# A change to a kernel

A Trainium2 kernel in Tile for eight cores. Each change is traced through the code before it is run; then its result is given, and at the end why.

## The inputs

From the reference program:

~~~python
D_MODEL = 1024
BATCH = 1
SEQ = 512
DEPTH = 1
SSM_HEADS = 16
SSM_HEAD_DIM = 64
SSM_WIDTH = SSM_HEADS * SSM_HEAD_DIM
SSM_GROUPS = 2
SSM_STATE = 128
SSM_CONV = 4
SSM_CHUNK = 256
SSM_CONV_WIDTH = SSM_WIDTH + 2 * SSM_GROUPS * SSM_STATE
MLA_HEADS = 8
MLA_Q_RANK = 384
MLA_KV_RANK = 256
MLA_NOPE_DIM = 128
MLA_ROPE_DIM = 64
MLA_V_DIM = 128
MLA_WIDTH = MLA_HEADS * MLA_V_DIM
MIX_WIDTH = SSM_WIDTH + MLA_WIDTH
ATTN_BLOCK = 128
ROPE_THETA = 10000.0
IN_SPLITS = (SSM_WIDTH, SSM_CONV_WIDTH, SSM_HEADS, MLA_Q_RANK, MLA_KV_RANK, MLA_ROPE_DIM)
IN_WIDTH = sum(IN_SPLITS)
PEER_HEADS = 8
PEER_N_KEYS = 128
PEER_N_EXPERTS = PEER_N_KEYS ** 2
PEER_HALF_DIM = 128
PEER_TOPK = 16
PEER_TOKEN_BLOCK = 128
DEEPNORM_ALPHA = (2.0 * DEPTH) ** 0.25
DEEPNORM_BETA = (8.0 * DEPTH) ** -0.25
NORM_EPS = 1e-5
kernel_name = 'hybrid_ssd_mla_peer_block'
~~~

The reference program's inputs, by name, type and shape, before any split over the cores:

~~~text
x: bfloat16 [1, 512, 1024]
ln_in_g: bfloat16 [1024]
ln_in_b: bfloat16 [1024]
w_in: bfloat16 [1, 1024, 3280]
conv_w: bfloat16 [1, 4, 1536]
conv_b: bfloat16 [1, 1536]
dt_bias: bfloat16 [1, 16]
a_log: bfloat16 [1, 16]
d_skip: bfloat16 [1, 16]
ssm_norm_g: bfloat16 [1, 1024]
q_norm_g: bfloat16 [1, 384]
w_q_b: bfloat16 [1, 384, 1536]
kv_norm_g: bfloat16 [1, 256]
w_kv_b: bfloat16 [1, 256, 2048]
w_out: bfloat16 [1, 2048, 1024]
ln_mix_g: bfloat16 [1, 1024]
ln_mix_b: bfloat16 [1, 1024]
w_query: bfloat16 [1, 1024, 2048]
sub_keys: bfloat16 [1, 8, 2, 128, 128]
u_table: bfloat16 [1, 16384, 1024]
v_table: bfloat16 [1, 16384, 1024]
ln_ffn_g: bfloat16 [1, 1024]
ln_ffn_b: bfloat16 [1, 1024]
~~~

## The kernel

This version passes the check below. Parts that the changes do not touch are left out, as marked.

~~~python
import numpy as np
from concourse import mybir
import concourse.bass as bass
from concourse.libnrt import PhysicalAddress, get_dma_mask_from_physical, logical_to_physical_core_id
AL = mybir.AluOpType
AF = mybir.ActivationFunctionType
F32, F16, BF, I32 = mybir.dt.float32, mybir.dt.float16, mybir.dt.bfloat16, mybir.dt.int32
X = mybir.AxisListType.X
G8 = [list(range(8))]
ALPHA = 2.0 ** 0.25
EPS = 1e-5
def input_shard_spec():
    ax = ("core_a", "core_b", "hbm")
    return {
        "x": (None, ax, None), "u_table": (None, ax, None), "v_table": (None, ax, None),
        "w_q_b": (None, None, ax), "w_kv_b": (None, None, ax),
        "a_log": (None, ax), "d_skip": (None, ax),
        "w_query": (None, None, ax), "sub_keys": (None, ax, None, None, None),
    }
def tables():
    import ml_dtypes
    f16 = np.zeros((128, 520), np.float16)
# ... lines 23 to 32 left out
    f32[:, 128:256] = np.broadcast_to(np.arange(128, dtype=np.int32)[None, :], (128, 128)).view(np.float32)
    half = 32
    inv = (10000.0 ** (-np.arange(half, dtype=np.float64) / half))
    ang = np.arange(512, dtype=np.float64)[None, :] * inv[:, None]
    cs = np.concatenate([np.cos(ang), np.cos(ang), -np.sin(ang), np.sin(ang)], 0).astype(np.float16)
    it = np.repeat(np.arange(128, dtype=np.float16), 16)
    it = np.broadcast_to(it[None, :], (128, 2048)).copy()
    bf = np.zeros((128, 512), np.float32)
    bf[:, 0:128] = p == f
# ... lines 42 to 51 left out
def kernel(tc, ins, outs):
    nc = tc.nc
    V_, S_, T_, P_ = nc.vector, nc.scalar, nc.tensor, nc.gpsimd
# ... lines 55 to 64 left out
    with tc.sbuf_pool(name="big", bufs=1) as pool, tc.sbuf_pool(name="sm", bufs=1) as sm, \
            tc.psum_pool(name="ps", bufs=1) as psp:
        def T(name, shape, dt, off):
            return pool.tile(shape, dt, name=name, offset=off)
        def ps(shape=(128, 512), dt=F32, tag="m"):
            return psp.tile(list(shape), dt, name="ps_" + tag, tag=tag, bufs={"m": 4, "pj": 3, "s": 1}[tag])
        xt = T("xt", [64, 1024], BF, 40960)
        ht = T("ht", [64, 1024], F16, 43008)
        hx = [T(f"hx{h}", [128, 8, 256], F16, 57344 + 4096 * h) for h in range(2)]
        wm = T("wm", [128, 8, 512], BF, 65536)
        wl = T("wl", [128, 8, 720], BF, 73728)
        UT = T("UT", [128, 8, 8, 256], BF, 0)
        Wo = T("Wo", [128, 16, 1024], BF, 86016)
        C0 = 118784
        c16 = sm.tile([128, 520], F16, name="c16t")
        c32 = sm.tile([128, 256], F32, name="c32t")
        rows = sm.tile([13, 128], BF, name="rows")
        rowc = sm.tile([8, 128], BF, name="rowc")
        cbr = sm.tile([128, 256], BF, name="cbr")
        half = sm.tile([128, 512], BF, name="half")
        rowa = sm.tile([16, 128], BF, name="rowa")
        rowb = sm.tile([16, 128], BF, name="rowb")
        hd = sm.tile([80, 4], BF, name="hd")
        selt = sm.tile([128, 66], F16, name="selt")
        skn = sm.tile([128, 2, 128], BF, name="skn")
        subkT = sm.tile([128, 256], BF, name="subkT")
        Wq = T("Wq", [128, 8, 256], BF, 78848)
        cbf = sm.tile([128, 256], BF, name="cbft")
        ones = sm.tile([128, 128], BF, name="ones")
        onek = sm.tile([128, 128], BF, name="onek")
        lnt = [sm.tile([128, 256], BF, name=f"ln{b}") for b in range(2)]
        wqb = T("wqb", [128, 3, 256], BF, 32768)
        wkb = T("wkb", [128, 2, 256], BF, 34304)
        cst = T("cst", [128, 512], F16, 35328)
        cso = sm.tile([128, 64], F16, name="cso")
        idb = sm.tile([128, 128], BF, name="idb")
        S_.dma_start(out=c16[:, 0:128], in_=d16[:, 0:128])
        w_in = i_["w_in"][0].rearrange("(k p) n -> p k n", p=128)
        nc.sync.dma_start(out=xt[:], in_=i_["x"][0])
        S_.dma_start(out=rowa[0:8, :], in_=i_["ln_in_g"].rearrange("(k p) -> k p", p=128))
# ... lines 105 to 115 left out
        aex = sm.tile([2, 1], F32, name="aex")
        P_.dma_start(out=hd[0:2, 1:2], in_=i_["a_log"].rearrange("o h -> h o"))
        P_.dma_start(out=rows[5:13, :], in_=i_["ssm_norm_g"].rearrange("o (k p) -> (o k) p", p=128))
        def load_wm(j, o):
            nc.sync.dma_start(out=wm[:, :, j * 128:(j + 1) * 128], in_=w_in[:, :, bass.ds(o, 128)])
        nc.sync.dma_start(out=cso[:], in_=dcs[:, bass.ds(pid * 64, 64)])
        load_wm(1, obc + 1024)
# ... lines 123 to 126 left out
        def gate(dst, src):
            V_.tensor_copy(dst, src)
# ... lines 129 to 132 left out
        def load_2(src):
            gate(wm[0:1, 0, 0:1], src[:, 0:1])
            load_wm(0, pid * 128 + 1024)
        def load_3(src):
            gate(wqb[0:1, 0, 0:1], src)
            nc.sync.dma_start(out=wqb[:, :, 0:192], in_=wq_)
            nc.sync.dma_start(out=wkb[:], in_=i_["w_kv_b"][0].rearrange("(k p) n -> p k n", p=128))
            nc.sync.dma_start(out=cst[:], in_=dcs[:, :])
            nc.sync.dma_start(out=cbf[:], in_=dbf[:, 256:512])
            nc.sync.dma_start(out=c16[:, 128:520], in_=d16[:, 128:520])
            load_wm(3, pid * 128)
        def load_4(src):
            gate(Wo[0:1, 8, 0:1], src)
            for a, b in ((8, 12), (12, 16), (0, 4), (4, 6)):
                nc.sync.dma_start(out=Wo[:, a:b, :], in_=wo[:, a:b, :])
            for j, n in enumerate(["ln_mix_g", "ln_mix_b"]):
                nc.sync.dma_start(out=rowb[8 * j:8 * j + 8, :], in_=i_[n].rearrange("o (k p) -> (o k) p", p=128))
        def load_5():
            for b, n in enumerate("gb"):
                for q in range(4):
                    nc.sync.dma_start(out=lnt[b][q * 32:(q + 1) * 32, :],
                                      in_=i_[f"ln_ffn_{n}"][0, q * 256:(q + 1) * 256].partition_broadcast(32))
        def load_u(ks):
            for i in ks:
                nc.sync.dma_start_transpose(out=UT[:, i], in_=u[i])
        id16, mask01 = c16[:, 0:128], c16[:, 128:256]
        idbf, onesbf, mnb = idb[:], ones[:], cbf[:, 0:128]
        pav, iot = c32[:, 0:128], c32[:, 128:256].bitcast(I32)
        selB, s4, selh = c16[0:66, 256:512], c16[0:66, 512:516], cbf[0:66, 128:256]
        NOS = mybir.DependencyInfo(mybir.DependencyClass.NoSync, mybir.DependencyReason.DATA)
        def table_after(name, *insts):
            t = S_.preload_act_table_set(name)
            for inst in insts:
                tc.add_manual_dep(t.ins, inst.ins.name, NOS, reason="table set")
        eps = sm.tile([128, 4], F32, name="eps")
# ... lines 168 to 171 left out
        def rsq_pool(dst, var):
            P_.tensor_scalar(out=dst, in0=var, scalar1=EPS, scalar2=None, op0=AL.add)
            P_.tensor_tensor(out=dst, in0=dst, in1=eps[:, 2:3], op=AL.pow)
        def rsq_act(dst, var, scale=1.0):
            S_.activation(dst, var, AF.Ln, bias=eps[:, 0:1], scale=scale)
            S_.activation(dst, dst, AF.Exp, scale=-0.5)
        def exch(pairs, kind):
            with tc.collective(replica_groups=G8, shared_outs=[d[:] for d, _, _ in pairs], sems=1) as cc:
                inc = 0
                for d, s, pat in pairs:
                    inc += cc.remote_dma_broadcast_einops(d[:], s, remote_sem=cc.sems[0], **{kind: pat})
                cc.wait_inc(cc.sems[0], inc, acquire=[d[:] for d, _, _ in pairs])
        def exch2(pairs, kind):
            with tc.collective(replica_groups=G8, shared_outs=[d[:] for d, _, _ in pairs], sems=len(pairs)) as cc:
                incs = [cc.remote_dma_broadcast_einops(d[:], a, remote_sem=cc.sems[n], **{kind: pat})
                        for n, (d, a, pat) in enumerate(pairs)]
                for n, (d, a, pat) in enumerate(pairs):
                    cc.wait_inc(cc.sems[n], incs[n], acquire=[d[:]])
# ... lines 190 to 194 left out
        D0 = L1 + 13312
        ah = T("ah", [66, 512], F16, D0 + 6144)
        st = sm.tile([64, 2, 6], F32, name="st")
        mv = sm.tile([64, 4], F32, name="mv")
        hdf = sm.tile([80, 4], F32, name="hdf")
        aneg = sm.tile([2, 1], F32, name="aneg")
        hTo = sm.tile([128, 8, 64], F16, name="hTo")
# ... lines 202 to 217 left out
        rt = T("rt", [64, 2, 512], F16, L1 + 5120)
        dv, dm = [T(n, [2, 512], F32, D0 + 2048 * i) for i, n in enumerate(["dv", "dm"])]
        acu = T("acu", [2, 512], F32, D0 + 7168)
        dec = T("dec", [128, 2, 1280], F16, A0 + 4096)
        M = T("M", [128, 2, 1280], F16, A0 + 9216)
        cbT = T("cbT", [128, 1280], F16, C0 + 10368)
        xdt = T("xdt", [128, 8, 64], F16, C0 + 12928)
        yS = T("yS", [128, 512], F16, C0 + 13952)
        yf = T("yf", [128, 512], F16, C0 + 14976)
        Pm = T("Pm", [128, 4, 512], F16, D0 + 17408)
        PT = T("PT", [128, 4, 512], F16, A0)
        yM = T("yM", [128, 512], F16, L1 + 9216)
        th = [T(f"th{k}", [128, 512], F32, D0 + 9216 + 2048 * k) for k in range(4)]
        sz = T("sz", [128, 512], F16, C0 + 9344)
        vec = sm.tile([128, 13], F32, name="vec")
        vecc = sm.tile([128, 8], F32, name="vecc")
        veca = sm.tile([128, 16], F32, name="veca")
        vecb = sm.tile([128, 16], F32, name="vecb")
        gbm = sm.tile([128, 2, 8, 64], F16, name="gbm")
        gS = sm.tile([128, 8, 64], F16, name="gS")
        ho = sm.tile([128, 8, 64], F16, name="ho")
        acT = sm.tile([128, 20], F32, name="acT")
        nac = sm.tile([128, 8], F32, name="nac")
        stat = sm.tile([128, 4, 4], F32, name="stat")
        SC = 192.0 ** -0.5
        off = [0, 512, 1024, 896]
        hk = lambda k: hx[k // 4][:, :, (k % 4) * 64:(k % 4 + 1) * 64]
        lk = lambda j: lg[:, :, j * 64:(j + 1) * 64]
        def rope(o, dst, tmp, cs):
            V_.tensor_tensor(out=tmp[:, 0, :], in0=o[0:64, :], in1=cs[0:64, :], op=AL.mult)
            V_.tensor_tensor(out=tmp[:, 1, :], in0=o[64:128, :], in1=cs[64:128, :], op=AL.mult)
            V_.tensor_tensor(out=dst[0:64, :], in0=tmp[:, 0, :], in1=tmp[:, 1, :], op=AL.add)
        ET = mybir.EngineType
        with tc.manual_schedule(engines={ET.PE, ET.DVE, ET.Activation, ET.SP}):
            grp_pe, half_v, half_s = T_.partition_id() // 4, (V_.partition_id() % 2) * 256, (S_.partition_id() % 2) * 256
            wps = ps(tag="s")
            for i in range(8):
                T_.matmul(wps[:], warm[:, 0:128], warm[:], start=True, stop=True)
            V_.bn_stats(st[:, 0, :], xt[:, 0:512])
            V_.tensor_copy(idb[:], id16)
            V_.bn_stats(st[:, 1, :], xt[:, 512:1024])
            V_.bn_aggr(mv[:, 0:2], st[:])
            S_.activation(mv[:, 2:3], mv[:, 1:2], AF.Ln, bias=eps[0:64, 0:1])
            S_.activation(mv[:, 2:3], mv[:, 2:3], AF.Exp, scale=-0.5)
            for b in range(2):
                V_.tensor_scalar(out=ht[:, b * 512:(b + 1) * 512], in0=xt[:, b * 512:(b + 1) * 512], scalar1=mv[:, 0:1],
                                 scalar2=mv[:, 2:3], op0=AL.subtract, op1=AL.mult)
            pt = [ps((128, 256), F16) for h in range(2)]
            for k in range(8):
                T_.transpose(pt[k // 4][:, (k % 4) * 64:(k % 4 + 1) * 64], ht[:, k * 128:(k + 1) * 128], id16[0:64, 0:64])
            rbf = ps((128, 16), BF)
            T_.transpose(rbf[:], rowa[:], idbf[0:16, 0:16])
            V_.tensor_copy(veca[:], rbf[:])
            for i in range(4):
                T_.matmul(wps[:], warm[:, 0:128], warm[:], start=True, stop=True)
            for k in range(8):
                if k < 4:
                    V_.tensor_scalar(out=hTo[:, k, :], in0=pt[0][:, k * 64:(k + 1) * 64], scalar1=veca[:, k:k + 1],
                                     scalar2=veca[:, 8 + k:9 + k], op0=AL.mult, op1=AL.add)
                else:
                    S_.activation(hTo[:, k, :], pt[1][:, (k - 4) * 64:(k - 3) * 64], AF.Identity, bias=veca[:, 8 + k:9 + k],
                                  scale=veca[:, k:k + 1])
            blk = tc.collective(replica_groups=G8, shared_outs=[hx[0][:], hx[1][:], lg[:], bcr[:], rM[:], rS[:]], sems=6)
            cc = blk.__enter__()
            incs = [cc.remote_dma_broadcast_einops(hx[h][:], hTo[:, 4 * h:4 * h + 4].rearrange("p d t -> p (d t)"),
                                                   remote_sem=cc.sems[h], repeat="R p f -> S p R f") for h in range(2)]
            for h in range(2):
                cc.wait_inc(cc.sems[h], incs[h], acquire=[hx[h][:]])
            load_2(hTo[0:1, 7, 0:3])
            V_.memset(lo[64:128, 5, :], 0.0)
            V_.memset(ones[:], 1.0)
            V_.memset(half[:], 0.5)
            V_.memset(onek[:], 1.0 / 1024)
            V_.memset(qp[64:128, :], 0.0)
            V_.memset(dm[:], 1.0)
            V_.memset(ah[:], 0.0)
            pl, pk, pt5 = ps((128, 3, 64)), ps((128, 2, 64)), ps((128, 64), tag="pj")
            for (c, r0, m) in ((656, 0, 64), (0, 64, 16)):
                for k in range(8):
                    T_.matmul(pt5[r0:r0 + m, :], wl[:, k, c:c + m], hTo[:, k, :], start=(k == 0), stop=(k == 7))
            for j in range(5):
                for k in range(8):
                    T_.matmul((pl[:, j, :] if j < 3 else pk[:, j - 3, :]), wl[:, k, 16 + j * 128:144 + j * 128], hTo[:, k, :], start=(k == 0), stop=(k == 7))
            V_.tensor_copy(hdf[64:80, 0:1], hd[64:80, 0:1])
            D_ = slice(64, 80)
            V_.tensor_scalar(out=dq[0][D_], in0=pt5[D_, :], scalar1=hdf[D_, 0:1], scalar2=None, op0=AL.add)
            S_.activation(dq[1][D_], dq[0][D_], AF.Abs)
            V_.tensor_tensor(out=kt[:, 0, :], in0=pt5[0:64, :], in1=cso[0:64, :], op=AL.mult)
            V_.tensor_tensor(out=kt[0:32, 1, :], in0=pt5[32:64, :], in1=cso[96:128, :], op=AL.mult)
            V_.tensor_tensor(out=kt[32:64, 1, :], in0=pt5[0:32, :], in1=cso[64:96, :], op=AL.mult)
            V_.tensor_tensor(out=lo[0:64, 5, :], in0=kt[:, 0, :], in1=kt[:, 1, :], op=AL.subtract)
            rbf = ps((128, 13), BF)
            T_.transpose(rbf[:], rows[:], idbf[0:13, 0:13])
            V_.tensor_copy(vec[:], rbf[:])
            rbf = ps((128, 8), BF)
            T_.transpose(rbf[:], rowc[:], idbf[0:8, 0:8])
            V_.tensor_scalar(out=vecc[:], in0=rbf[:], scalar1=0.5, scalar2=None, op0=AL.mult)
            for j in range(4, 8):
                V_.tensor_scalar(out=diag[:, j, :], in0=id16, scalar1=vecc[:, j:j + 1], scalar2=None, op0=AL.mult)
            S_.activation(dq[1][D_], dq[1][D_], AF.Exp, scale=-1.0)
            S_.activation(sql[:, 0:3], pl[:, 0:3, :], AF.Square, scale=384.0 ** -0.5)
            S_.activation(sql[:, 3:5], pk[:], AF.Square, scale=256.0 ** -0.5)
            V_.tensor_tensor(out=lo[:, 0:3], in0=pl[:], in1=vec[:, 0:3].unsqueeze(2).to_broadcast([128, 3, 64]), op=AL.mult)
            V_.tensor_tensor(out=lo[:, 3:5], in0=pk[:], in1=vec[:, 3:5].unsqueeze(2).to_broadcast([128, 2, 64]), op=AL.mult)
            pss = ps((128, 2, 64))
            for g, (a, b) in enumerate([(0, 3), (3, 5)]):
                for k in range(a, b):
                    T_.matmul(pss[:, g, :], onesbf, sql[:, k, :], start=(k == a), stop=(k == b - 1))
            S_.activation(rl[:], pss[:], AF.Ln, bias=eps[:, 0:1])
            S_.activation(dq[1][D_], dq[1][D_], AF.Ln, bias=eps[D_, 1:2])
            S_.activation(rl[:], rl[:], AF.Exp, scale=-0.5)
            V_.scalar_tensor_tensor(out=dq[2][D_], in0=dq[0][D_], scalar=0.0, in1=dq[1][D_], op0=AL.max, op1=AL.add)
            V_.tensor_copy(lo[D_, 5, :], dq[2][D_])
            V_.tensor_tensor(out=lo[96:112, 5, :], in0=dq[2][D_], in1=lo[D_, 5, :], op=AL.subtract)
            V_.tensor_tensor(out=lo[:, 0:3], in0=lo[:, 0:3], in1=rl[:, 0:1, :].to_broadcast([128, 3, 64]), op=AL.mult)
            V_.tensor_tensor(out=lo[:, 3:5], in0=lo[:, 3:5], in1=rl[:, 1:2, :].to_broadcast([128, 2, 64]), op=AL.mult)
            inc = cc.remote_dma_broadcast_einops(lg[:], lo[:].rearrange("p j t -> p (j t)"), remote_sem=cc.sems[2],
                                                 repeat="R p f -> S p R f")
            load_3(lo[0:1, 4, 0:1])
            S_.activation(aex[:], hd[0:2, 1:2], AF.Exp)
            S_.preload_act_table_set("exp_and_others")
            conv = {}
            def conv_in(j, cp, mid=None):
                o = ps(tag="pj")
                for k in range(8):
                    if k == 6 and mid:
                        mid()
                    T_.matmul(o[:], wm[:, k, j * 128:(j + 1) * 128], hk(k), start=(k == 0), stop=(k == 7))
                uu = T(f"u{j}", [128, 528], F16, C0 + j * 1056)
                V_.memset(uu[:, 0:3], 0.0)
                cp(uu[:, 3:515], o[:])
                conv[j] = uu
            def conv_taps(j, tag):
                o = ps(tag=tag)
                for t in range(4):
                    T_.matmul(o[:], diag[:, j * 4 + t, :], conv[j][:, t:t + 512], start=(t == 0), stop=False)
                T_.matmul(o[:], cbr[:, j * 128:(j + 1) * 128], half[:], start=False, stop=True)
                return o
            conv_in(1, S_.copy)
            obcp = conv_taps(1, "pj")
            S_.activation(th[1][:, 0:256], obcp[:, bass.ds(half_s, 256)], AF.Tanh)
            for j in range(4):
                V_.tensor_scalar(out=diag[:, j, :], in0=id16, scalar1=vecc[:, j:j + 1], scalar2=None, op0=AL.mult)
            V_.scalar_tensor_tensor(out=bco[:], in0=th[1][:, 0:256], scalar=1.0, in1=obcp[:, bass.ds(half_v, 256)], op0=AL.add, op1=AL.mult)
            inc3 = cc.remote_dma_broadcast_einops(bcr[:], bco[:], remote_sem=cc.sems[3], repeat="R p f -> S p R f")
            cc.wait_inc(cc.sems[2], inc, acquire=[lg[:]])
            cc.wait_inc(cc.sems[3], inc3, acquire=[bcr[:]])
            load_4(bco[0:1, 0:1])
            V_.tensor_copy(wqb[:, :, 192:224], wqb[:, :, 160:192])
            V_.tensor_copy(wqb[:, :, 224:256], wqb[:, :, 128:160])
            pd = ps((66, 512))
            conv_in(0, S_.copy, lambda: T_.matmul(pd[:], selt[:], lk(5), start=True, stop=True))
            V_.tensor_tensor_scan(acu[:], dm[:], pd[0:2, :], 0.0, AL.mult, AL.add)
            S_.copy(ah[64:66, :], pd[64:66, :])
            oq = ps()
            for k in range(3):
                T_.matmul(oq[:], wqb[:, k, 128:256], lk(k), start=(k == 0), stop=(k == 2))
            rope(oq, qp, rt, cst)
            okn = ps()
            for k in range(2):
                T_.matmul(okn[:], wkb[:, k, 0:128], lk(3 + k), start=(k == 0), stop=(k == 1))
            S_.copy(kn[:], okn[:])
            oqn = ps()
            for k in range(3):
                T_.matmul(oqn[:], wqb[:, k, 0:128], lk(k), start=(k == 0), stop=(k == 2))
            S_.copy(qn[:], oqn[:])
            ov = ps(tag="m")
            for R in range(8):
                for k in range(2):
                    T_.matmul(ov[(R % 2) * 64:(R % 2 + 1) * 64, (R // 2) * 128:(R // 2 + 1) * 128],
                              lg[:, R, (3 + k) * 64:(4 + k) * 64], wkb[:, k, 128:256], start=(k == 0), stop=(k == 1))
            S_.copy(Vt[:], ov[:].rearrange("p (a b) -> p a b", b=128))
            seg = {}
            def seg_in(e, js, tag):
                o = ps(tag=tag)
                c = 0
                for j in js:
                    w = 512 - 128 * j
                    T_.matmul(o[:, c:c + w], selB[:, e * 128:(e + 1) * 128], ah[:, j * 128:512], start=True, stop=False,
                              skip_group_check=True)
                    T_.matmul(o[:, c:c + 128], mnb, idbf, start=False, stop=True, skip_group_check=True)
                    seg[e, j] = o[:, c:c + w]
                    c += w
            def decay(e, j):
                w = 512 - 128 * j
                S_.activation(dec[:, e, off[j]:off[j] + w], seg[e, j], AF.Exp, bias=nac[:, 2 * j + e:2 * j + e + 1])
            sco = {}
            def scores(i, tag):
                w = 128 * (i + 1)
                o = sco[i] = ps(tag=tag)
                sl = slice(i * 128, (i + 1) * 128)
                T_.matmul(o[:, 0:w], qn[:, sl], kn[:, 0:w], start=True, stop=False)
                T_.matmul(o[:, i * 128:w], idbf, mnb, start=False, stop=True, skip_group_check=True)
                T_.matmul(o[:, 0:w], qp[:, sl], lg[:, 0:2 * i + 2, 320:384], start=False, stop=True)
                V_.tensor_reduce(out=stat[:, i, 0:1], in_=o[:, 0:w], axis=X, op=AL.max)
                V_.tensor_scalar(out=stat[:, i, 1:2], in0=stat[:, i, 0:1], scalar1=-SC, scalar2=None, op0=AL.mult)
            def softmax(i):
                w = 128 * (i + 1)
                S_.activation(Pm[:, i, 0:w], sco[i][:, 0:w], AF.Exp, bias=stat[:, i, 1:2], scale=SC, accum_out=stat[:, i, 2:3])
            def normal(i):
                w = 128 * (i + 1)
                V_.reciprocal(stat[:, i, 3:4], stat[:, i, 2:3])
                V_.tensor_scalar(out=Pm[:, i, 0:w], in0=Pm[:, i, 0:w], scalar1=stat[:, i, 3:4], scalar2=None, op0=AL.mult)
            bcf, g1k = bcr[:].rearrange("p r t -> p (r t)"), grp_pe * 1024
            def cbm(js, tag):
                o = ps(tag=tag)
                c = 0
                for j in js:
                    w = 512 - 128 * j
                    T_.matmul(o[:, c:c + w], bcf[:, bass.ds(g1k + j * 128, 128)], bcf[:, bass.ds(g1k + 512 + j * 128, w)], start=True, stop=True,
                              skip_group_check=True)
                    c += w
                return o[:, 0:c]
            def mul(e, a, src):
                b = a + src.shape[-1]
                V_.tensor_tensor(out=M[:, e, a:b], in0=dec[:, e, a:b], in1=src, op=AL.mult)
            V_.tensor_scalar(out=ah[0:2, :], in0=acu[:], scalar1=aex[:], scalar2=None, op0=AL.mult)
            V_.scalar_tensor_tensor(out=ah[32:34, :], in0=acu[:], scalar=aex[:], in1=ah[0:2, :], op0=AL.mult, op1=AL.subtract)
            scores(3, "pj")
            softmax(3)
# ... lines 438 to 441 left out
            for i in (2, 1, 0):
                softmax(i)
            S_.activation(th[0][:], co[:], AF.Tanh)
            c0 = cbm((0,), "pj")
            S_.copy(cbT[:, 0:512], c0)
            tp = ps((128, 20))
            for j in range(4):
                T_.matmul(tp[:, 4 * j:4 * j + 4], ah[:, j * 128:(j + 1) * 128], s4, start=True, stop=True)
            T_.matmul(tp[:, 16:17], selh, hd[0:66, 2:3], start=True, stop=True)
            V_.tensor_copy(acT[:, 0:17], tp[:, 0:17])
# ... lines 452 to 456 left out
            seg_in(0, (2,), "m")
            zp = ps(tag="pj")
            for k in range(4):
                T_.matmul(zp[:], wm[:, k, 384:512], hk(k), start=(k == 0), stop=False)
            for i in (3, 2, 1, 0):
                normal(i)
            for j in (0, 1, 3, 2):
                decay(0, j)
            seg_in(1, (0,), "m")
            seg_in(1, (1, 3), "m")
            xsT = T("cv0", [128, 512], F16, C0 + 6272)
            V_.scalar_tensor_tensor(out=xsT[:], in0=th[0][:], scalar=1.0, in1=co[:], op0=AL.add, op1=AL.mult)
            mul(0, 0, cbT[:, 0:512])
            o = ps((128, 1024), F16, tag="pj")
            for j, c in ((0, 0), (1, 384), (3, 512)):
                for i in range(j, 4):
                    T_.transpose(o[:, c + i * 128:c + (i + 1) * 128], Pm[:, i, j * 128:(j + 1) * 128], id16)
            for j, c in ((0, 0), (1, 384), (3, 512)):
                V_.tensor_copy(PT[:, j, j * 128:512], o[:, c + j * 128:c + 512])
            c13 = cbm((1, 3), "s")
            decay(1, 0)
            decay(1, 1)
            S_.copy(cbT[:, 512:1024], c13)
            decay(1, 3)
            o = ps((128, 1024), F16, tag="pj")
            for i in range(2, 4):
                T_.transpose(o[:, i * 128:(i + 1) * 128], Pm[:, i, 256:384], id16)
            xp = o[:, 512:1024]
            for j in range(4):
                T_.transpose(xp[:, j * 128:(j + 1) * 128], xsT[:, j * 128:(j + 1) * 128], id16)
            V_.tensor_copy(PT[:, 2, 256:512], o[:, 256:512])
            V_.tensor_tensor(out=xdt[:].rearrange("p (j e) d -> p j e d", j=4), in0=xp.rearrange("p (j e d) -> p j e d", j=4, e=2),
                             in1=a4[:, :, 2:4].unsqueeze(3).to_broadcast([128, 4, 2, 64]), op=AL.mult)
            mul(0, 512, cbT[:, 512:1024])
            mul(1, 0, cbT[:, 0:512])
            mul(1, 512, cbT[:, 512:1024])
            seg_in(1, (2,), "m")
            c2 = cbm((2,), "m")
            decay(1, 2)
            o = ps(tag="s")
            for j in range(4):
                T_.matmul(o[:, j * 128:512], Vt[:, j, :], PT[:, j, j * 128:512], start=(j == 0), stop=True,
                          skip_group_check=(j > 0))
            S_.copy(yM[:], o[:])
            V_.tensor_copy(Wo[0:1, 6, 0:1], M[0:1, 1, 512:513])
            nc.sync.dma_start(out=Wo[:, 6:8, :], in_=wo[:, 6:8, :])
            for k in range(4, 8):
                T_.matmul(zp[:], wm[:, k, 384:512], hk(k), start=False, stop=(k == 7))
            S_.activation(th[3][:], zp[:], AF.Tanh, scale=0.5)
            S_.preload_act_table_set("natural_log_exp_and_others")
            mul(0, 1024, c2)
            mul(1, 1024, c2)
            V_.scalar_tensor_tensor(out=sz[:], in0=th[3][:], scalar=1.0, in1=zp[:], op0=AL.add, op1=AL.mult)
            inc = cc.remote_dma_broadcast_einops(rM[:], yM[:].rearrange("p (s f) -> p s f", s=8), remote_sem=cc.sems[4], rearrange=A2A)
            cc.wait_inc(cc.sems[4], inc, acquire=[rM[:]])
            yp = ps()
            def y_mm(e, j, a, b, first, last):
                a = max(a, j * 128)
                T_.matmul(yp[e * 64:(e + 1) * 64, a:b], xdt[:, 2 * j + e, :], M[:, e, off[j] + a - j * 128:off[j] + b - j * 128],
                          start=first, stop=last, skip_group_check=True)
            for j in (0, 1, 3, 2):
                y_mm(0, j, 0, 512, j == 0, j == 2)
            for h, js in ((0, (0, 1)), (1, (0, 1, 3, 2))):
                for j in js:
                    y_mm(1, j, h * 256, h * 256 + 256, h + j == 0, j == js[-1])
            for h in range(2):
                c = slice(h * 256, (h + 1) * 256)
                V_.scalar_tensor_tensor(out=yf[:, c], in0=xsT[:, c], scalar=dsk, in1=yp[:, c], op0=AL.mult, op1=AL.add)
                V_.tensor_tensor(out=yS[:, c], in0=yf[:, c], in1=sz[:, c], op=AL.mult)
            V_.tensor_copy(Wq[0:1, 0, 0:1], yS[0:1, 0:1])
            nc.sync.dma_start(out=Wq[:], in_=i_["w_query"][0].rearrange("(k p) n -> p k n", p=128))
            V_.tensor_scalar(out=ho[:], in0=hTo[:], scalar1=ALPHA, scalar2=None, op0=AL.mult)
            V_.tensor_scalar(out=gS[:], in0=vec[:, 5:13].unsqueeze(2).to_broadcast([128, 8, 64]), scalar1=0.5, scalar2=None, op0=AL.mult)
            inc = cc.remote_dma_broadcast_einops(rS[:], yS[:].rearrange("p (s f) -> p s f", s=8), remote_sem=cc.sems[5], rearrange=A2A)
            cc.wait_inc(cc.sems[5], inc, acquire=[rS[:]])
            blk.__exit__(None, None, None)
            load_u((0, 1))
            nc.sync.dma_start(out=skn[:], in_=i_["sub_keys"][0, 0].rearrange("h n d -> n h d"))
            nc.sync.dma_start(out=c32[:], in_=d32[:, :])
            sqS = T("sqS", [128, 8, 64], BF, 65536)
            rSg = T("rSg", [128, 8, 64], F16, 66560)
            r16 = T("r16", [128, 8, 64], F16, 67584)
            sqr = T("sqr", [128, 8, 64], BF, 68608)
            x2T = T("x2T", [128, 8, 64], F16, 69632)
            rsb = sm.tile([128, 64], F32, name="rsb")
            st2 = sm.tile([128, 3, 64], F32, name="st2")
            mr = sm.tile([128, 2, 64], F16, name="mr")
# ... lines 544 to 557 left out
            V_.tensor_copy(gbm[:], vecb[:].rearrange("p (a b) -> p a b", a=2).unsqueeze(3).to_broadcast([128, 2, 8, 64]))
            V_.tensor_tensor(out=rm[:], in0=ho[:], in1=p3(pM[:]), op=AL.add)
            S_.activation(sqS[:], rS[:], AF.Square)
            for d in range(8):
# ... lines 562 to 569 left out
            for n, h in enumerate(ha):
                w = h.stop - h.start
                V_.tensor_tensor(out=r16[:, h], in0=p3(pS[n][:, 0:w * 64]), in1=bc(rsb[:], w), op=AL.mult)
                V_.tensor_tensor(out=r16[:, h], in0=r16[:, h], in1=rm[:, h], op=AL.add)
                if n == 0:
                    S_.activation(sqr[:, h], r16[:, h], AF.Square)
                else:
                    V_.tensor_tensor(out=sqr[:, h], in0=r16[:, h], in1=r16[:, h], op=AL.mult)
            for h in ha:
                for c, z in ((0, r16), (64, sqr)):
                    for d in range(h.start, h.stop):
                        T_.matmul(pm[:, c:c + 64], onek[:], z[:, d, :], start=(c + d == 0), stop=(d == 7), skip_group_check=True)
            V_.tensor_copy(mr[:, 0, :], pm[:, 0:64])
            V_.tensor_tensor(out=st2[:, 0, :], in0=mr[:, 0, :], in1=mr[:, 0, :], op=AL.mult)
            V_.tensor_tensor(out=st2[:, 1, :], in0=pm[:, 64:128], in1=st2[:, 0, :], op=AL.subtract)
            S_.activation(st2[:, 2, :], st2[:, 1, :], AF.Ln, bias=eps[:, 0:1])
            S_.activation(mr[:, 1, :], st2[:, 2, :], AF.Exp, scale=-0.5)
            for h in hs:
                V_.tensor_tensor(out=r16[:, h], in0=r16[:, h], in1=bc(mr[:, 0, :], 4), op=AL.subtract)
# ... lines 589 to 591 left out
            def keep_up(n):
                for i in range(n):
                    T_.matmul(wps[:], onesbf, Wo[:, 0, 0:512], start=True, stop=True)
            keep_up(7)
            xa = [T(f"xa{h}", [128, 8, 256], F16, 32768 + 4096 * h) for h in range(2)]
            for h in hs:
                V_.tensor_tensor(out=x2T[:, h], in0=r16[:, h], in1=bc(mr[:, 1, :], 4), op=AL.mult)
                V_.tensor_tensor(out=x2T[:, h], in0=x2T[:, h], in1=gbm[:, 1, h], op=AL.add)
            exch2([(xa[h], x2T[:, 4 * h:4 * h + 4].rearrange("p d t -> p (d t)"), "R p f -> S p R f") for h in range(2)], "repeat")
            Vx = T("Vx", [128, 16, 1024], BF, C0)
            V_.tensor_copy(Vx[0:1, 0:1, 0:1], x2T[0:1, 4, 0:1].unsqueeze(2))
            x2 = sm.tile([128, 256], F16, name="x2")
            x2a = sm.tile([128, 8, 32], F16, name="x2a")
            V_.tensor_scalar(out=x2a[:], in0=x2T[:, :, 32:64], scalar1=ALPHA, scalar2=None, op0=AL.mult)
            o = ps((128, 256), F16)
            for d in range(8):
                T_.transpose(o[(d // 2) * 32:(d // 2 + 1) * 32, (d % 2) * 128:(d % 2 + 1) * 128], x2T[:, d, 0:32], id16)
            V_.tensor_copy(x2[:], o[:])
            o = ps((128, 256), BF)
            for h in range(2):
                T_.transpose(o[:, h * 128:(h + 1) * 128], skn[:, h, :], idbf)
            V_.tensor_copy(subkT[:], o[:])
            S_.preload_act_table_set("gelu_and_others")
            keep_up(4)
        with tc.manual_schedule(engines={ET.PE, ET.SP}):
            xk = lambda k: xa[k // 4][:, :, (k % 4) * 64:(k % 4 + 1) * 64]
            v = i_["v_table"][0].rearrange("(n p) d -> p n d", p=128)
            E0 = C0 + 49152
            iot16 = T("iot16", [128, 128, 16], F16, E0)
            load_u(range(2, 8))
            nc.sync.dma_start(out=iot16[:], in_=dit[:, :].rearrange("p (n t) -> p n t", t=16))
            def load_v(h):
                nc.sync.dma_start(out=Vx[:, h * 4:(h + 1) * 4, :], in_=v[:, h * 4:(h + 1) * 4, :])
            load_v(0)
            hg = T("hg", [128, 16, 512], F16, C0 + 32768)
            xc = lambda k: xa[k // 4][:, :, (k % 4) * 64:(k % 4 + 1) * 64].rearrange("p r (c t) -> p c r t", c=4)
            gelu = []
            def u_mm(i):
                o = ps(tag="pj")
                for k in range(8):
                    T_.matmul(o[:], UT[:, i // 2, k, (i % 2) * 128:(i % 2 + 1) * 128], xc(k), start=(k == 0), stop=(k == 7))
                gelu.append(S_.activation(hg[:, i, :], o[:], AF.Gelu))
            qT = T("qT", [128, 2, 512], F16, E0 + 4096)
            for h in range(2):
                o = ps()
                for k in range(8):
                    T_.matmul(o[:], Wq[:, k, h * 128:(h + 1) * 128], xk(k), start=(k == 0), stop=(k == 7))
                S_.copy(qT[:, h, :], o[:])
            u_mm(0)
            pk0 = T("pk0", [128, 8, 128], F32, 40960)
            pk1 = T("pk1", [128, 8, 128], F32, 45056)
            t16_ = T("t16_", [128, 4, 2, 16], F32, 49152)
            for a in range(2):
                o = ps()
                for ii in range(2):
                    i = 2 * a + ii
                    for h in range(2):
                        T_.matmul(o[:, (2 * ii + h) * 128:(2 * ii + h + 1) * 128], qT[:, h, i * 128:(i + 1) * 128],
                                  subkT[:, h * 128:(h + 1) * 128], start=True, stop=True)
                V_.scalar_tensor_tensor(out=pk0[:, a * 4:(a + 1) * 4, :].bitcast(I32),
                                        in0=o[:].bitcast(I32).rearrange("p (a b) -> p a b", b=128), scalar=~0x7F,
                                        in1=iot.unsqueeze(1).to_broadcast([128, 4, 128]),
                                        op0=AL.bitwise_and, op1=AL.bitwise_or)
            for i in range(1, 6):
                u_mm(i)
            for g in range(8):
                d = t16_[:, g // 2, g % 2, :]
                V_.max(d[:, 0:8], pk0[:, g, :])
                V_.match_replace(out=pk1[:, g, :], in_to_replace=d[:, 0:8], in_values=pk0[:, g, :], imm_value=-3.0e38)
                V_.max(d[:, 8:16], pk1[:, g, :])
            tv = T("tv", [128, 4, 2, 16], F32, 49664)
            ti = T("ti", [128, 4, 2, 16], I32, 50176)
            nm = sm.tile([128, 4, 2, 1], F32, name="nm")
            V_.tensor_scalar(out=tv[:].bitcast(I32), in0=t16_[:].bitcast(I32), scalar1=~0x7F, scalar2=None, op0=AL.bitwise_and)
            V_.tensor_scalar(out=ti[:, :, 0, :], in0=t16_[:, :, 0, :].bitcast(I32), scalar1=0x7F, scalar2=7,
                             op0=AL.bitwise_and, op1=AL.logical_shift_left)
            V_.tensor_scalar(out=ti[:, :, 1, :], in0=t16_[:, :, 1, :].bitcast(I32), scalar1=0x7F, scalar2=None, op0=AL.bitwise_and)
            V_.tensor_copy(nm[:, :, 0, :], tv[:, :, 0, 0:1])
            V_.tensor_scalar(out=nm[:, :, 1, :], in0=tv[:, :, 1, 0:1], scalar1=1.0, scalar2=None, op0=AL.add)
            V_.tensor_tensor(out=tv[:], in0=tv[:], in1=nm[:].to_broadcast([128, 4, 2, 16]), op=AL.subtract)
            NCD = 54
# ... lines 673 to 676 left out
            for (a, na, nb) in [(0, 1, 16), (1, 1, 8), (2, 2, 5), (4, 4, 3), (8, 8, 1)]:
                n = na * nb
                for (dst, src, op) in ((cv, tv, AL.add), (ci, ti, AL.bitwise_or)):
                    if nb == 1:
                        V_.tensor_tensor(out=dst[:, :, o0:o0 + n], in0=src[:, :, 0, a:a + na],
# ... lines 682 to 699 left out
            sme = sm.tile([128, 4, 2], F32, name="sme")
            V_.tensor_scalar(out=tw[:].bitcast(I32), in0=tt[:].bitcast(I32), scalar1=~0x3FFF, scalar2=None, op0=AL.bitwise_and)
            S_.activation(tw[:], tw[:], AF.Tanh, bias=eps[:, 3:4], scale=0.5)
            V_.tensor_scalar(out=ij[:, 0], in0=tt[:].bitcast(I32), scalar1=0x780, scalar2=7,
                             op0=AL.bitwise_and, op1=AL.logical_shift_right)
# ... lines 705 to 710 left out
            td = T("td", [128, 4, 16], F32, 56320)
            V_.tensor_scalar(out=td[:], in0=tw[:], scalar1=-1.0, scalar2=1.0, op0=AL.mult, op1=AL.add)
            V_.reciprocal(td[:], td[:])
            V_.scalar_tensor_tensor(out=tw[:], in0=tw[:], scalar=1.0, in1=td[:], op0=AL.add, op1=AL.mult)
            V_.tensor_reduce(out=sme[:, :, 0], in_=tw[:], axis=X, op=AL.add)
            V_.reciprocal(sme[:, :, 1], sme[:, :, 0])
            V_.tensor_tensor(out=pkk[:, :, 2, 0:16], in0=tw[:], in1=sme[:, :, 1:2].to_broadcast([128, 4, 16]), op=AL.mult)
# ... lines 718 to 722 left out
            pg = [sm.tile([128, 64], F16, name=f"pg{c}") for c in range(4)]
            exch([(pg[c], pks[c * 32:c * 32 + 16, :, :], "R k S f -> S (R k) f") for c in range(4)], "rearrange")
        with tc.manual_schedule(engines={ET.PE, ET.SP, ET.DVE}):
            AI = T("AI", [128, 4, 128, 16], F16, 86016)
            BJ = T("BJ", [128, 4, 128, 16], F16, 102400)
# ... lines 728 to 730 left out
            AS = T("AS", [128, 8, 16], F16, 73728)
            AR = T("AR", [128, 16, 16], F16, 73984)
            U_AT = [(6, 7, 8, 9), (10,), (11,), (12,)]
# ... lines 734 to 745 left out
            for c in range(4):
                for i in U_AT[c]:
                    u_mm(i)
                for b in range(4):
# ... lines 750 to 755 left out
                    else:
                        S_.copy(dst, src)
                with tc.collective(replica_groups=G8, shared_outs=[Gr[c]], sems=1) as cc:
                    inc = cc.remote_dma_broadcast_einops(Gr[c].rearrange("p s i t -> p s (i t)"),
# ... lines 760 to 781 left out
            def vmm(h, ds, tag, dst):
                o = ps((128, 256 * len(ds)), tag=tag)
                for e, d in enumerate(ds):
                    for i in range(16):
                        T_.matmul(o[:, e * 256:(e + 1) * 256], Vx[:, i, d * 128:(d + 1) * 128], hg[:, i, h * 256:(h + 1) * 256],
                                  start=(i == 0), stop=(i == 15), skip_group_check=True)
                for e in range(len(ds)):
                    S_.copy(dst(e).rearrange("p r (c t) -> p c r t", c=2),
                            o[:, e * 256:(e + 1) * 256].rearrange("p (c r t) -> p c r t", c=2, r=8))
            def vpart(h, q):
                vmm(h, (2 * q, 2 * q + 1), "m" if (h, q) in ((0, 3), (1, 0)) else "pj", lambda e: vs[:, h, q, :, e, :])
                exch([(vr[h][q], vs[:, h, q], "R p S e f -> S p R e f")], "rearrange")
            def vlast():
                for e in range(2):
                    vmm(1, (6 + e,), "pj", lambda _: ws[:, e])
                exch2([(vl[e], ws[:, e], A2A) for e in range(2)], "rearrange")
            def fin(h, d):
                return fins[h][(d // 2) * 32:(d // 2 + 1) * 32, (d % 2) * 128:(d % 2 + 1) * 128]
            def vsum(h, q):
                a = vr[h][q]
                for w in (4, 2, 1):
                    V_.tensor_tensor(out=a[:, 0:w], in0=a[:, 0:w], in1=a[:, w:2 * w], op=AL.add)
            def turn(h):
                fins.append(ps((128, 256), F32, tag="m"))
                for q, a in enumerate(vr[h]):
                    for e in range(2):
                        T_.matmul(fin(h, 2 * q + e), a[:, 0, e, :], id16, start=(e == 0), stop=(h == 0), skip_group_check=True)
            out = outs[0][0].rearrange("(r t) d -> t r d", r=8)
            def final(h):
                m2 = sm.tile([128, 2], F32, name=f"m2{h}")
                q2 = sm.tile([128, 4], F32, name=f"q2{h}")
                st3 = sm.tile([128, 6], F32, name=f"st3{h}")
                if h == 0:
                    V_.scalar_tensor_tensor(out=r3[h][:], in0=x2[:], scalar=ALPHA, in1=fins[h][:], op0=AL.mult, op1=AL.add)
                    r = r3[h]
                else:
                    r = fins[h]
                V_.bn_stats(st3[:], r[:])
                V_.bn_aggr(m2[:], st3[:])
                V_.scalar_tensor_tensor(out=m2[:, 1:2], in0=m2[:, 0:1], scalar=m2[:, 0:1], in1=m2[:, 1:2], op0=AL.mult, op1=AL.add)
                o = ps((128, 2), tag="s")
                T_.matmul(o[:], pav, m2[:], start=True, stop=True)
                V_.tensor_scalar(out=q2[:, 2:3], in0=o[:, 0:1], scalar1=o[:, 0:1], scalar2=o[:, 1:2], op0=AL.mult, op1=AL.subtract)
                rsq_act(q2[:, 3:4], q2[:, 2:3], -1.0)
                V_.scalar_tensor_tensor(out=r3[h][:], in0=r[:], scalar=o[:, 0:1], in1=lnt[0][:], op0=AL.subtract, op1=AL.mult)
                V_.scalar_tensor_tensor(out=ob[h][:], in0=r3[h][:], scalar=q2[:, 3:4], in1=lnt[1][:], op0=AL.mult, op1=AL.add)
                if h == 0:
                    exch([(oa[h], ob[h][:], "R p f -> S p R f")], "repeat")
# ... lines 830 to 843 left out
            def store(h, eng, r0, r1, src):
                for q in range(4):
                    eng[q % len(eng)].dma_start(out=out[h * 32:(h + 1) * 32, r0:r1, q * 256:(q + 1) * 256],
                                                in_=src[q * 32:(q + 1) * 32])
        with tc.manual_schedule(engines={ET.PE, ET.DVE, ET.Activation, ET.SP}):
# ... lines 849 to 866 left out
            for e in range(2):
                a = vl[e]
                for w in (4, 2):
                    V_.tensor_tensor(out=a[:, 0:w], in0=a[:, 0:w], in1=a[:, w:2 * w], op=AL.add)
                for w in range(2):
                    T_.matmul(fin(1, 6 + e), a[:, w, :], id16, start=False, stop=(w == 1), skip_group_check=True)
            final(1)
            store(1, (S_,), 0, 1, ob[1][:].unsqueeze(1))
# ... lines 875 to 877 left out
~~~

## The check

Each version is built for the chip and then run in the instruction-level simulator with its race detector on. The run must end, and the outputs must be finite and agree with the reference within bounds. A version can fail by a data race, a semaphore race, a deadlock, NaN or inf, wrong values, a read of memory that it has not written, or a refusal by the build. The simulator fills memory that was never written with NaN and refuses most reads of bytes that still belong to an earlier tile. Tile gives a tile its slot at its first write; tiles of one tag take their slots in the order in which the code first writes them, while other ready work may be reordered; a deadlock over slots is found when the kernel is built. The race detector takes semaphore waits and drains, with what follows from them, as order. Queue order serves between TensorE's matmuls and transposes, except in the row-tile case below; on another engine it does not order a compute instruction's write after an earlier compute instruction's read, whatever the distance. It also counts as data races, when nothing orders them, two engines on one PSUM bank and 32-partition quadrant, reads included; two matmuls from different row tiles of one tiling mode into one bank and quadrant; and two Pool instructions in which different Q7 cores both read or both write the same 16 partitions, the cores being counted from each operand's start partition. A wait on an engine's compute instruction covers its earlier compute instructions. Most reads of SBUF or PSUM bytes last written under another tensor's name are refused, padding included.

## Change 1, to the kernel above

~~~diff
--- before.py
+++ after.py
@@ -250,8 +250,11 @@
         ET = mybir.EngineType
         with tc.manual_schedule(engines={ET.PE, ET.DVE, ET.Activation, ET.SP}):
             grp_pe, half_v, half_s = T_.partition_id() // 4, (V_.partition_id() % 2) * 256, (S_.partition_id() % 2) * 256
+            V_.memset(ones[:], 1.0)
+            V_.memset(half[:], 0.5)
+            V_.memset(onek[:], 1.0 / 1024)
             wps = ps(tag="s")
-            for i in range(8):
+            for i in range(6):
                 T_.matmul(wps[:], warm[:, 0:128], warm[:], start=True, stop=True)
             V_.bn_stats(st[:, 0, :], xt[:, 0:512])
             V_.tensor_copy(idb[:], id16)
@@ -285,12 +288,7 @@
                 cc.wait_inc(cc.sems[h], incs[h], acquire=[hx[h][:]])
             load_2(hTo[0:1, 7, 0:3])
             V_.memset(lo[64:128, 5, :], 0.0)
-            V_.memset(ones[:], 1.0)
-            V_.memset(half[:], 0.5)
-            V_.memset(onek[:], 1.0 / 1024)
             V_.memset(qp[64:128, :], 0.0)
-            V_.memset(dm[:], 1.0)
-            V_.memset(ah[:], 0.0)
             pl, pk, pt5 = ps((128, 3, 64)), ps((128, 2, 64)), ps((128, 64), tag="pj")
             for (c, r0, m) in ((656, 0, 64), (0, 64, 16)):
                 for k in range(8):
@@ -340,7 +338,7 @@
             def conv_in(j, cp, mid=None):
                 o = ps(tag="pj")
                 for k in range(8):
-                    if k == 6 and mid:
+                    if k == 2 and mid:
                         mid()
                     T_.matmul(o[:], wm[:, k, j * 128:(j + 1) * 128], hk(k), start=(k == 0), stop=(k == 7))
                 uu = T(f"u{j}", [128, 528], F16, C0 + j * 1056)
@@ -358,16 +356,18 @@
             S_.activation(th[1][:, 0:256], obcp[:, bass.ds(half_s, 256)], AF.Tanh)
             for j in range(4):
                 V_.tensor_scalar(out=diag[:, j, :], in0=id16, scalar1=vecc[:, j:j + 1], scalar2=None, op0=AL.mult)
+            V_.memset(dm[:], 1.0)
+            V_.memset(ah[:], 0.0)
             V_.scalar_tensor_tensor(out=bco[:], in0=th[1][:, 0:256], scalar=1.0, in1=obcp[:, bass.ds(half_v, 256)], op0=AL.add, op1=AL.mult)
             inc3 = cc.remote_dma_broadcast_einops(bcr[:], bco[:], remote_sem=cc.sems[3], repeat="R p f -> S p R f")
             cc.wait_inc(cc.sems[2], inc, acquire=[lg[:]])
             cc.wait_inc(cc.sems[3], inc3, acquire=[bcr[:]])
             load_4(bco[0:1, 0:1])
-            V_.tensor_copy(wqb[:, :, 192:224], wqb[:, :, 160:192])
-            V_.tensor_copy(wqb[:, :, 224:256], wqb[:, :, 128:160])
             pd = ps((66, 512))
             conv_in(0, S_.copy, lambda: T_.matmul(pd[:], selt[:], lk(5), start=True, stop=True))
             V_.tensor_tensor_scan(acu[:], dm[:], pd[0:2, :], 0.0, AL.mult, AL.add)
+            V_.tensor_copy(wqb[:, :, 192:224], wqb[:, :, 160:192])
+            V_.tensor_copy(wqb[:, :, 224:256], wqb[:, :, 128:160])
             S_.copy(ah[64:66, :], pd[64:66, :])
             oq = ps()
             for k in range(3):
@@ -493,6 +493,9 @@
             seg_in(1, (2,), "m")
             c2 = cbm((2,), "m")
             decay(1, 2)
+            for k in range(4, 8):
+                T_.matmul(zp[:], wm[:, k, 384:512], hk(k), start=False, stop=(k == 7))
+            S_.activation(th[3][:], zp[:], AF.Tanh, scale=0.5)
             o = ps(tag="s")
             for j in range(4):
                 T_.matmul(o[:, j * 128:512], Vt[:, j, :], PT[:, j, j * 128:512], start=(j == 0), stop=True,
@@ -500,13 +503,10 @@
             S_.copy(yM[:], o[:])
             V_.tensor_copy(Wo[0:1, 6, 0:1], M[0:1, 1, 512:513])
             nc.sync.dma_start(out=Wo[:, 6:8, :], in_=wo[:, 6:8, :])
-            for k in range(4, 8):
-                T_.matmul(zp[:], wm[:, k, 384:512], hk(k), start=False, stop=(k == 7))
-            S_.activation(th[3][:], zp[:], AF.Tanh, scale=0.5)
             S_.preload_act_table_set("natural_log_exp_and_others")
+            V_.scalar_tensor_tensor(out=sz[:], in0=th[3][:], scalar=1.0, in1=zp[:], op0=AL.add, op1=AL.mult)
             mul(0, 1024, c2)
             mul(1, 1024, c2)
-            V_.scalar_tensor_tensor(out=sz[:], in0=th[3][:], scalar=1.0, in1=zp[:], op0=AL.add, op1=AL.mult)
             inc = cc.remote_dma_broadcast_einops(rM[:], yM[:].rearrange("p (s f) -> p s f", s=8), remote_sem=cc.sems[4], rearrange=A2A)
             cc.wait_inc(cc.sems[4], inc, acquire=[rM[:]])
             yp = ps()
@@ -632,11 +632,13 @@
                     T_.matmul(o[:], UT[:, i // 2, k, (i % 2) * 128:(i % 2 + 1) * 128], xc(k), start=(k == 0), stop=(k == 7))
                 gelu.append(S_.activation(hg[:, i, :], o[:], AF.Gelu))
             qT = T("qT", [128, 2, 512], F16, E0 + 4096)
+            qo = [ps(), ps()]
+            for a in range(2):
+                for h in range(2):
+                    for k in range(4 * a, 4 * a + 4):
+                        T_.matmul(qo[h][:], Wq[:, k, h * 128:(h + 1) * 128], xk(k), start=(k == 0), stop=(k == 7))
             for h in range(2):
-                o = ps()
-                for k in range(8):
-                    T_.matmul(o[:], Wq[:, k, h * 128:(h + 1) * 128], xk(k), start=(k == 0), stop=(k == 7))
-                S_.copy(qT[:, h, :], o[:])
+                S_.copy(qT[:, h, :], qo[h][:])
             u_mm(0)
             pk0 = T("pk0", [128, 8, 128], F32, 40960)
             pk1 = T("pk1", [128, 8, 128], F32, 45056)
~~~

### Trace

1. Hunks in order.
 - H1: `memset` of `ones`, `half`, `onek` (tiles of the `sm` pool) becomes DVE's first work in the block; warm-up matmuls into `wps` (tag "s") go from 8 to 6.
 - H2: the five old memsets are dropped; those of `lo[64:128, 5]` and `qp[64:128]` stay.
 - H3: `conv_in` runs `mid()` at k == 2, not k == 6 (`pd`, tag "m"; `o`, tag "pj").
 - H4: `dm` and `ah` are memset after the `diag` loop; the two `wqb` copies go behind the scan.
 - H5/H6: `zp` matmuls k = 4..7 and the Tanh into `th[3]` go before the PV matmuls; `sz` goes before the two `mul(…, 1024, c2)`.
 - H7: the query projection holds two "m" banks, `qo[0]` and `qo[1]`, with k split 0..3 and 4..7.

2. H1. Printed readers of the three tiles: `ones` through `onesbf` in the `pss` matmuls and `keep_up`; `half` in `conv_taps`; `onek` in the `pm` matmuls. All come later than both the old and the new write. The tiles have their own names in `sm`, so moving the write overlays nothing. `wps` with six trips: each trip has start=True and stop=True, so 6 or 8 leave the same state, and no printed line reads the result. DVE's `bn_stats` of `xt` now stands behind three memsets that wait on no data. Only time changes.

3. H2 with H4, `dm` and `ah`. `dm` is D0+2048..4096 and `ah` is D0+6144..7168. First reader of `dm`: `V_.tensor_tensor_scan(acu[:], dm[:], pd[0:2, :], …)`, after the new memset. `ah` writers afterwards: `S_.copy(ah[64:66, :], …)`, then rows 0:2 and 32:34; first readers: `scores`' neighbours `seg_in` and the `tp` matmuls, which take all 66 rows. The memset of all 66 rows precedes each partial write in code, so the zeros in 2:32 and 34:64 survive.

4. Does something written between the old and new points (`dq`, `kt`, `sql`, `rl`, `lo`, `th[1]`) share those bytes? Several of those definitions are left out. In the earlier code `dm` and `ah` were already live throughout that span, up to the scan and `seg_in`; a tile taking their bytes there would have had to wait for those later reads, a deadlock found when the kernel is built. `th[1]` is D0+11264..13312, clear of both. The later birth therefore meets no new neighbour. An earlier tenant has had its accesses traced before either point.

5. H3, trips of `conv_in(0, …)`. k=0: start=True into `o`. k=1 accumulates. k=2: `mid()` writes `pd` with start=True, stop=True, then k=2 goes on into `o`. k=7: stop=True. Could the start in `pd` clear `o`'s written bits? The Trainium skill, in the PSUM page, limits the clearing to the 2 KiB bank holding the output. `pd` is 512 fp32, one bank of tag "m"; `o` is a bank of tag "pj". The sums in `o` stay intact.

6. Does the earlier `mid()` make PE wait in a cycle? It needs `selt` and `lk(5)`, hence the `lg` arrival, `cc.wait_inc(cc.sems[2], inc, …)`. Each core sends `lg` before its `conv_in(1)`, and neither that send nor `bcr`'s send needs any `conv_in(0)` matmul. PE waits at k=2 for something already sent by all cores. No cycle. Shapes: `selt` 128×66, `lk(5)` 8×64 = 512 columns, output 66×512.

7. H4, `wqb`. `load_3` fills columns 0:192; the copies take 160:192 to 192:224 and 128:160 to 224:256. The reader `T_.matmul(oq[:], wqb[:, k, 128:256], …)` still follows both in code, so the dependency is drawn. DVE order is now the `uu` memset, the scan (waits for `pd`), then the copies; PE reaches `oq` only after `pd`. The wait runs one way. The scan reads `pd` partitions 0:2 and ScalarE 64:66; besides lying in different quadrants, they keep their code order for Tile's same-bank serialization.

8. H5, PSUM. `zp` opened with k=0..3, start only at k=0; now k=4..7 come right after `c2`. No later tile can own that "pj" slot, since the Tanh and `sz` still read `zp`. k=4 has start=False on bits set by k=0 in its own bank; k=7 closes. `hk(k)` for k=4..7 lies in `hx[1]`, already read by `conv_in(1)` and `conv_in(0)`, and `wm[:, k, 384:512]` comes with the same `load_wm(3, …)` as for k=0..3. The Tanh precedes the `sz` read of the same bank through `th[3]` itself.

9. H5, SBUF. `th[3]` is D0+15360..17408 and is now written before the PV matmuls read `PT` and `Vt`. Can `PT` (A0..A0+4096) overlap it? That needs A0+4096 above D0+15360 and A0 below D0+17408. `dec` starts at A0+4096 and is 5120 bytes long, so it would start between D0+15360 and D0+21504 and end above D0+20480. That meets `Pm` (D0+17408..21504) in every case. `decay(0, j)` writes `dec` while `Pm` waits for its transposes, so the passing layout rules the overlap out. `Vt`'s offset is in a left-out line; no printed line puts it among the `th` tiles, and that point stays open but unlikely.

10. H6, `sz` at C0+9344..10368 is written before the last reads of `dec`. Overlap? `cbT` starts at C0+10368 and is live with `dec`, as is `xsT` at C0+6272..7296. A 5120-byte `dec` touching `sz` without touching `cbT` would start between C0+4225 and C0+5248 and so cover `xsT`. Ruled out. `M` outlives `sz`'s write in both versions.

11. H5/H6, order of waits. ScalarE: `decay(1, 2)`, Tanh, copy of `yM`, preload. The Tanh needs `zp` k=7, which is ahead on PE. DVE: the gate copy, `sz`, then the muls that free `c2`; `yp` takes an "m" slot later on PE. PE → ScalarE → DVE, with no edge back to an earlier PE step. The "s" bank of the PV output waits on `S_.copy(cbT[:, 512:1024], c13)`, earlier on ScalarE. Tables: the skill's ScalarE page lists tanh in `exp_and_others`; the Tanh sits ahead of the preload of the log set, beside Exp and copies.

12. H7, trips. a=0: h=0, k=0..3, start at k=0 into `qo[0]`; h=1 likewise into `qo[1]`. a=1: h=0, k=4..7, stop at 7; h=1 likewise. Separate banks, each with one start and a full set of eight terms: values as before. Slots: tag "m" has 4; the printed earlier tiles here (transpose outputs for `x2` and `subkT`) are evacuated by copies ahead of this code, so two at once need no later instruction. First writes come in the order `qo[0]`, `qo[1]`, then the key scores. `xk(0..3)` is `xa[0]` and `xk(4..7)` is `xa[1]`, each acquired by its own semaphore in `exch2`. Both copies fill `qT` before its matmul readers.

13. Weighing. No remote send, semaphore index or increment changed, so no new semaphore race is met. The riskiest new access is the Tanh into `th[3]` ahead of the PV reads; for `PT` it is closed by `dec = T("dec", …, A0 + 4096)` against `Pm`, and for `Vt` a left-out offset remains. The forecast is a pass.

Verdict before the run: it passes the check (chance of passing: 89 in 100).

### Result

The version passed the check.

## Why change 1 passed

A near version read memory that it had not written, or went out of bounds:

~~~text
concourse.bass_interp.WorkerFailure: Worker process crashed during simulation: 1 (exit code 1), 2 (exit code 1), 4 (exit code 1)
Worker 1 raised RuntimeError: Attempt to read data for sbuf tensor wqb_131 (id: 32) accessed memory that's partially uninitialized
(The other workers' errors are in this exception's `raised`, and on stderr.)
~~~

From that version to this one:

~~~diff
--- before.py
+++ after.py
@@ -367,4 +367,6 @@
             conv_in(0, S_.copy, lambda: T_.matmul(pd[:], selt[:], lk(5), start=True, stop=True))
             V_.tensor_tensor_scan(acu[:], dm[:], pd[0:2, :], 0.0, AL.mult, AL.add)
+            V_.tensor_copy(wqb[:, :, 192:224], wqb[:, :, 160:192])
+            V_.tensor_copy(wqb[:, :, 224:256], wqb[:, :, 128:160])
             S_.copy(ah[64:66, :], pd[64:66, :])
             oq = ps()
~~~

The rule comes from the message and the code: every byte that `oq` reads must have been written first. `load_3` brings in only `wqb[:, :, 0:192]`, yet `T_.matmul(oq[:], wqb[:, k, 128:256], lk(k), …)` reads 128 columns of each of the three k slices. Columns 192:256 have one source, the two copies 160:192 to 192:224 and 128:160 to 224:256, which place the two 32-column halves of the rotary part in swapped order.

The change takes both copies from before `pd` and sets them down after `V_.tensor_tensor_scan(acu[:], …)`. They still stand ahead of the `oq` loop, so Tile draws the edge from DVE to TensorE. Waiting behind the scan holds nothing up in a circle: the scan needs `pd`, which TensorE issues inside `conv_in(0, …)`, before `oq`.

The near version differs only by lacking those two lines. Its message, "sbuf tensor wqb_131" with memory "partially uninitialized", matches: 0:192 is filled and 192:256 is not. The message does not name the reader. It is likely the `oq` matmul at k = 0, the first printed read that reaches those columns. The passing kernel had the copies right after `load_4(bco[0:1, 0:1])`.

On a chip. No chip run of this version is shown, and a pass in the simulator leaves that open.

The trace in hindsight. One detail of step 3 is false, without effect on its conclusion: the first read of `ah` is not by `seg_in` or the `tp` matmuls, because `V_.scalar_tensor_tensor(out=ah[32:34, :], …, in1=ah[0:2, :], …)` already reads rows 0:2, and that too stands behind the memset. Step 6's "already sent by all cores" holds in each core's code order, not in time: a peer may lag, but no core's send of `lg` needs the waiting matmul, so there is still no cycle. Step 7 decides the case: it lists `load_3` filling 0:192, the two copies filling 192:256, and the reader 128:256 behind them in code, and it shows that the wait on `pd` runs one way. Step 13 ranked the Tanh into `th[3]` as the riskiest access instead, although the near run failed on `wqb`. Recounted, the layouts of steps 9 and 10 hold: `th[3]` ends where `Pm` begins, at D0+17408, and `sz` ends where `cbT` begins, at C0+10368. Steps 4 and 9 leaned on left-out offsets. The pass settles step 9's open doubt about `Vt`, and the placing of `dm` and `ah`, for the simulator's check.

To carry over. When a change moves copies that fill the columns of a tile which its DMA leaves out, check that they reappear ahead of the first read of the full width, and that what they now wait behind does not need that read.
